# A change to a kernel

A Trainium2 kernel in raw Bass. Each change is traced through the code before it is run; then its result is given, and at the end why.

## The inputs

From the reference program:

~~~python
D_MODEL = 1024
BATCH = 1
SEQ = 512
DEPTH = 1
DEC_BATCH = 8
DEC_SEQ = 4
PAST_LEN = 4096
PAGE_SIZE = 128
RWKV_HEADS = 8
RWKV_HEAD_DIM = 64
RWKV_WIDTH = RWKV_HEADS * RWKV_HEAD_DIM
LORA_W = 64
LORA_A = 64
LORA_V = 32
LORA_G = 128
RWKV_SPLITS = (RWKV_WIDTH, 2 * RWKV_WIDTH, 3 * RWKV_WIDTH, 3 * RWKV_WIDTH + LORA_W, 3 * RWKV_WIDTH + LORA_W + LORA_A)
RWKV_COLS = 3 * RWKV_WIDTH + LORA_W + LORA_A + LORA_G
GN_EPS = RWKV_HEAD_DIM * 1e-5
CONV_WIDTH = 31
CONV_CH = 512
CONV_BUF = CONV_WIDTH - 1
N_MEM = 256
MEM_HEADS = 4
MEM_HEAD_DIM = 128
MEM_WIDTH = MEM_HEADS * MEM_HEAD_DIM
N_BRANCH = 3
OFF_GLU = RWKV_COLS
OFF_Q = OFF_GLU + 2 * CONV_CH
OFF_GATE = OFF_Q + MEM_WIDTH
IN_COLS = OFF_GATE + N_BRANCH * D_MODEL
N_EXPERTS = 128
TOP_K = 8
D_EXPERT = 256
D_SHARED = 256
ROUTED_SCALE = 2.5
MOE_BLOCK = 64
LN_EPS = 1e-5
ALPHA = (2 * DEPTH) ** 0.25
BETA = (8 * DEPTH) ** -0.25
kernel_name = 'rwkv7_conformer_memattn_moe_deepnorm_step'
~~~

The reference program's inputs, by name, type and shape:

~~~text
x_prompt: float32 [1, 512, 1024]
x_sample: float32 [8, 4, 1024]
state_wkv: float32 [1, 8, 8, 64, 64]
state_shift: float32 [1, 8, 1024]
state_conv: float32 [1, 8, 30, 512]
cache_mem_k: float32 [1, 8, 256, 4, 128]
cache_mem_v: float32 [1, 8, 256, 4, 128]
mem_prompt: float32 [1, 256, 1024]
w_in: float32 [1, 1024, 6400]
w_in_vmix: float32 [0, 1024, 32]
mu_shift: float32 [1, 1792]
mu_vmix: float32 [0, 32]
w0: float32 [1, 512]
w_up: float32 [1, 64, 512]
a0: float32 [1, 512]
a_up: float32 [1, 64, 512]
v0: float32 [0, 512]
v_up: float32 [0, 32, 512]
g_up: float32 [1, 128, 512]
k_k: float32 [1, 512]
k_a: float32 [1, 512]
r_k: float32 [1, 8, 64]
lnx_g: float32 [1, 512]
lnx_b: float32 [1, 512]
w_o_a: float32 [1, 512, 1024]
conv_w: float32 [1, 31, 512]
conv_b: float32 [1, 512]
cn_g: float32 [1, 512]
cn_b: float32 [1, 512]
w_o_b: float32 [1, 512, 1024]
w_mem_kv: float32 [1, 1024, 1024]
w_o_c: float32 [1, 512, 1024]
w_out: float32 [1, 1024, 1024]
ln1_g: float32 [1, 1024]
ln1_b: float32 [1, 1024]
ln2_g: float32 [1, 1024]
ln2_b: float32 [1, 1024]
w_router: float32 [1, 1024, 128]
b_router: float32 [1, 128]
w_e1: float32 [1, 128, 1024, 256]
w_e3: float32 [1, 128, 1024, 256]
w_e2: float32 [1, 128, 256, 1024]
w_s1: float32 [1, 1024, 256]
w_s3: float32 [1, 1024, 256]
w_s2: float32 [1, 256, 1024]
~~~

## The kernel

This version passes the check below. Parts that the changes do not touch are left out, as marked.

~~~python
from contextlib import ExitStack
import concourse.bass as bass
from concourse import mybir
F32 = mybir.dt.float32
U32 = mybir.dt.uint32
I32 = mybir.dt.int32
ALU = mybir.AluOpType
ACT = mybir.ActivationFunctionType
AX = mybir.AxisListType
ds = bass.ds
P = 128
D = 1024
KD = D // P
SEQ, BS, TS = 512, 8, 4
SB = TS + 1
NS = BS * SB
NT = SEQ + NS
# ... lines 18 to 40 left out
TILES = [(i * P, P) for i in range(SEQ // P)] + [(SEQ, NS)]
NTT = len(TILES)
# ... lines 43 to 70 left out
        self.arena = self.sb("arena", [P, ARENA])
# ... lines 72 to 89 left out
    def sem(self, name):
        if name not in self.sems:
            self.sems[name] = self.nc.alloc_semaphore(name=name)
        return self.sems[name]
# ... lines 94 to 116 left out
def stage_load(nc, m, io):
# ... lines 118 to 130 left out
    for i, (c0, n) in enumerate(TILES):
        for g in range(2):
            groups.append((s_x[i], 16 if i < NTT - 1 else 16 * (1 + TS), n,
                           [xtok[0:n, i, (4 * g + k) * P:(4 * g + k + 1) * P] for k in range(4)],
                           xT[:, 4 * g:4 * g + 4, c0:c0 + n]))
# ... lines 136 to 327 left out
    up, down, before = m.at(O_UP, KW, SEQ), m.at(O_DOWN, KW, SEQ), cum
# ... lines 329 to 337 left out
    sem = m.sem
# ... lines 339 to 965 left out
    up, down, before = m.at(O_UP, KW, SEQ), m.at(O_DOWN, KW, SEQ), m.at(O_BEFORE, KW, NT)
# ... lines 967 to 983 left out
    sem = m.sem
# ... lines 985 to 1234 left out
    sem = m.sem
# ... lines 1236 to 1238 left out
    I = KD // 2
# ... lines 1240 to 1489 left out
O_HT = O_MERGED + KD * NT
O_INFO = O_HT + KD * NT
O_LN = O_INFO + NTT * NEP * 3
assert O_PLACE + NTT * NEP <= O_MERGED and O_LN + 2 * D <= O_TOP
O_SACT = O_MERGED
O_SSAM = O_SACT + 2 * NT
O_SSIL = O_SSAM + 2 * BS * TS
THIRD = NT // 3
O_REST = O_PLACE + NTT * NEP
O_PICK = O_REST + NTT * NE
assert O_PICK + 3 * NE <= O_MERGED
O_SMALLS = O_LN + 2 * D
assert O_SMALLS + 8 * NTT + 32 <= O_TOP
O_OH = O_TOP + 2 * WEXP
O_GATES = O_OH + 2 * NTT * P
assert O_GATES + 4 <= ARENA
O_XG = 2 * WEXP
O_XTE = O_XG + 2 * D
assert O_XTE + 2 * KD * P <= O_WS[0]
O_YG = O_SSIL + 2 * THIRD
O_HE = O_YG + 2 * D
O_SE = O_HE + DE
O_HTE = O_SE + DE
assert O_HTE + DE <= O_HT
O_RES = O_XTE + 2 * KD * P
O_W2S = O_RES + NTT * D
assert O_W2S + 2 * D <= O_PLACE
ABSENT = 4096.0
MAX_ROUNDS = (BS * TS + SEQ + SLOTS - 1) // SLOTS
NP = NE // 2
EARLY_GROUPS = ((0, 0, 3), (0, 1, 7))
def mix_programs(m, io):
    merged, hT = m.at(O_MERGED, KD, NT), m.at(O_HT, KD, NT)
    wout, xr, z = m.at(O_WOUT, KD, D), m.at(O_XROWS, 2, D), m.at(O_LNZ, 2, D)
    lnp, junk, wr = m.at(O_LN, 2, D), m.at(O_JUNK, D), m.at(O_WR, KD, NE)
    ws = [m.at(o, KD, DE) for o in O_WS]
    sact, ssil = m.at(O_SACT, 2, NT), m.at(O_SSIL, 2, THIRD)
    ssam = m.at(O_SSAM, 2, BS * TS)
    stats, score = m.at(O_MSTAT, NTT, 8), m.at(O_SCORE, NTT, NE)
    place, info, bias = m.at(O_PLACE, NTT, NEP), m.at(O_INFO, NTT, NEP, 3), m.at(O_BR, NE)
    picked, counts, rest = m.at(O_OH, NTT, NE), m.at(O_OH + NTT * NE, NTT, NE), m.at(O_REST, NTT, NE)
    sel, rank, gated = (m.at(O_PICK + x * NE, NE) for x in range(3))
    top8, small = m.at(O_SMALLS, NTT, 8), m.at(O_SMALLS + 8 * NTT, 32)
    xg, yg = m.at(O_XG, 2, D), m.at(O_YG, 2, D)
    xt, onehot = m.at(O_XTE, 2, KD, P), m.at(O_OH, 2, NTT, 2, SLOTS)
    hid, sil, hidT, gates = m.at(O_HE, DE), m.at(O_SE, DE), m.at(O_HTE, 2, P), m.at(O_GATES, 4)
    weights = [m.at(o, 3, 2 * D) for o in O_WEXP]
    w13 = [w[:, 0:2, :].rearrange("p x (c n) -> p x c n", c=KD) for w in weights]
    w2 = [w[:, 2, :].rearrange("p (c n) -> p c n", c=2) for w in weights]
    sem = m.sem
    s_pick, s_pos = sem("experts_picked"), sem("queue_places")
    s_z, s_mean, s_sq = sem("z_product"), sem("z_mean"), sem("z_squares")
    s_var, s_dev, s_h = sem("z_variance"), sem("z_deviation"), sem("h_rows_ready")
    s_ht0, s_hc0, s_rt, s_rc = sem("h_turned"), sem("h_turned_copied"), sem("router_done"), sem("router_copied")
    s_sh, s_ss, s_sa = sem("shared_hidden"), sem("shared_silu"), sem("shared_act")
    s_oh, s_slot, s_idx = sem("one_hot_ready"), sem("slots_found"), sem("slot_indices_ready")
    s_in = [sem(f"rows_gathered_{v}") for v in range(2)]
    s_out = [sem(f"rows_scattered_{v}") for v in range(2)]
    s_t, s_xt = sem("pair_rows_turned"), sem("pair_rows_copied")
    s_gu, s_sil, s_hid = sem("pair_products"), sem("pair_silu"), sem("pair_hidden")
    s_ht, s_hc, s_y = sem("hidden_turned"), sem("hidden_copied"), sem("pair_output")
    s_yv, s_ya = sem("output_scaled_vector"), sem("output_scaled_scalar")
    s_w13 = [sem(f"expert_w13_{v}") for v in range(2)]
    s_w2 = [sem(f"expert_w2_{v}") for v in range(2)]
    s_rounds = sem("rounds_known")
    S = SLOTS
    p_slot, p_turn, p_gu, p_ht, p_y = m.ps[0], m.ps[1:3], m.ps[3], m.ps[4], m.ps[5:7]
    def z_bank(i, h):
        n = TILES[i][1]
        at = HD * h if n <= HD else 0
        return m.ps[2 * (i % 2) + h][at:at + n, :]
    def rounds(eng):
        eng.wait_ge(s_rounds, 1)
        return eng.value_load(m.rounds[0:1, 0:1], min_val=1, max_val=MAX_ROUNDS)
    def sync(sp):
        sp.wait_ge(sem("x_again_1"), 16)
        for e in (2, 3):
            prefetch_expert(sp, m, io, e)
        for i, (c0, n) in enumerate(TILES):
            if i == NTT - 1:
# ... lines 1570 to 1577 stand in the diff
        def load(r, done, v, e):
            sp.wait_ge(s_gu, NP * r + done + 1)
            for t in range(2):
                load_w13(sp, m, io, e + t, 2 * v + t, s_w13[v])
            sp.wait_ge(s_y, NP * r + done + 1)
            for t in range(2):
                load_w2(sp, m, io, e + t, 2 * v + t, s_w2[v])
        with sp.Fori(0, count) as r:
            with sp.Fori(0, NP // 2 - 1) as i:
                for v in range(2):
                    load(r, 2 * i + v, v, 4 * i + 4 + 2 * v)
            with sp.If(r < count - 1):
                for v in range(2):
                    load(r, NP - 2 + v, v, 2 * v)
        res, w2s = m.at(O_RES, NTT, D), m.at(O_W2S, 2, D)
        for i, (c0, n) in enumerate(TILES[:-1]):
            sp.dma_start(res[:, i, :], io["h_rows"][c0:c0 + n, :]).then_inc(sem("h_rows_back"), 16)
        for t in range(TS):
            sp.dma_start(res[t:BS * TS:TS, NTT - 1, :], io["h_rows"][SEQ + 1 + t:NT:SB, :]).then_inc(sem("h_rows_back"), 16)
        sp.dma_start(w2s, io["w_s2"][0].rearrange("(k p) n -> p k n", p=P)).then_inc(sem("shared_down_loaded"), 16)
    def gpsimd(pool):
        pool.memset(score[:, NTT - 1, :], 1.0).then_inc(sem("score_zeroed"), 1)
        for x, name in enumerate(("ln1_g", "ln1_b")):
            pool.dma_start(lnp[:, x, :], io[name][0:1, :].to_broadcast([P, D]))\
                .then_inc(sem("ln1_loaded"), 16)
        pool.wait_ge(sem("tile_merged"), KD)
        for i, (c0, n) in enumerate(TILES):
            if i >= 2:
                pool.wait_ge(s_mean, i - 1)
            if i < NTT - 1:
                pool.dma_start(xr[:, i % 2, :], io["x_prompt"][0, c0:c0 + n, :]).then_inc(sem(f"x_again_{i}"), 16)
            else:
                pool.dma_start(xr[0:NS:SB, i % 2, :], io["state_shift"][0]).then_inc(sem(f"x_again_{i}"), 16)
                for t in range(TS):
                    pool.dma_start(xr[1 + t:NS:SB, i % 2, :], io["x_sample"][:, t, :]).then_inc(sem(f"x_again_{i}"), 16)
        pool.wait_ge(s_mean, NTT)
        pool.wait_ge(sem("h_rows_out_0"), 32)
        for v in range(2):
            pool.dma_start(xg[:, v, :], io["x_prompt"][0, 0:P, :]).then_inc(s_out[v], 16)
        for v in range(2):
            pool.wait_ge(s_out[v], 16)
        pool.wait_ge(sem("h_rows_out_0"), 48)
        pool.wait_ge(sem("h_rows_out_1"), 32)
        def gather(g, v, w):
            pool.wait_ge(s_idx, g + 2)
            pool.wait_ge(s_t, g + 1)
            pool.sem_inc(sem("gathers_begun"), 1)
            pool.indirect_dma_start(xg[:, v, :], None, io["h_rows"][:, :],
                                    bass.IndirectOffsetOnAxis(ap=m.index[:, w, 0:1], axis=0),
                                    bounds_check=NT - 1, oob_is_err=False).then_inc(s_in[v], 16)
        pool.sem_inc(s_t, 2)
        for n in range(AHEAD):
            gather(n, n, n)
        count = rounds(pool)
        with pool.Fori(0, count) as r:
            with pool.Fori(0, NP // 4) as i:
                for u in range(4):
                    n = 4 * i + u
                    gather(NP * r + n + AHEAD, u % 2, (u + AHEAD) % 4)
                    pool.wait_ge(s_yv, NP * r + n + 2)
                    pool.wait_ge(s_ya, NP * r + n + 2)
                    pool.sem_inc(sem("scatters_begun"), 1)
                    pool.indirect_dma_start(io["routed_rows"][:, :],
                                            bass.IndirectOffsetOnAxis(ap=m.index[:, u, 1:2], axis=0),
                                            yg[:, u % 2, :], None,
                                            bounds_check=NT * TOPK - 1, oob_is_err=False).then_inc(s_out[u % 2], 16)
    def tensor(pe):
        def product(i, ks):
            c0, n = TILES[i]
            if i >= 2 and ks[0] == 0:
                pe.wait_ge(s_mean, i - 1)
            for k in ks:
                if i == 0:
                    pe.wait_ge(sem("tile_merged"), k + 1)
                for h in range(2):
                    mm = pe.matmul(z_bank(i, h), merged[:, k, c0:c0 + n], wout[:, k, h * 512:(h + 1) * 512],
                                   start=(k == 0), stop=(k == KD - 1))
            if ks[-1] == KD - 1:
                mm.then_inc(s_z, 1)
        def turn_h(i):
            c0, n = TILES[i]
            pe.wait_ge(s_h, i + 1)
            if i >= 1:
                pe.wait_ge(s_hc0, i)
            for k in range(KD):
                mm = pe.transpose(m.ps[4 + k // 4][:, (k % 4) * n:(k % 4 + 1) * n], z[0:n, i % 2, k * P:(k + 1) * P],
                                  m.ident[0:n, 0:n])
            mm.then_inc(s_ht0, 1)
        def route(i):
            c0, n = TILES[i]
            pe.wait_ge(s_hc0, i + 1)
            if i >= 2:
                pe.wait_ge(s_rc, i - 1)
            for k in range(KD):
                mm = pe.matmul(m.ps[6 + i % 2][0:n, 0:NE], hT[:, k, c0:c0 + n], wr[:, k, :], start=(k == 0), stop=(k == KD - 1))
            mm.then_inc(s_rt, 1)
        def shared_half(x, j, first, bank):
            for k in range(KD):
                mm = pe.matmul(m.ps[bank][:, x * THIRD:(x + 1) * THIRD], ws[x][:, k, j * P:(j + 1) * P],
                               m.arena[:, ds(first + O_HT + k * NT, THIRD)], start=(k == 0), stop=(k == KD - 1))
            return mm
        def shared(x, g):
            j, third, bank = EARLY_GROUPS[g]
            mm = shared_half(x, j, third * THIRD, bank)
            if x == 1:
                mm.then_inc(s_sh, 1)
        def shared_late(j, first, done):
            pe.wait_ge(s_sa, done)
            shared_half(0, j, first, 7)
            shared_half(1, j, first, 7).then_inc(s_sh, 1)
        def find_slots(g, n, v):
            pe.wait_ge(s_oh, g + 1)
            pe.wait_ge(s_idx, g + 1)
            for i in range(NTT):
                mm = pe.matmul(p_slot[:, 0:6], onehot[:, v, i].rearrange("p e s -> p (e s)"),
                               info[:, i, ds(2 * n, 2), :].rearrange("p e x -> p (e x)"), start=(i == 0), stop=(i == NTT - 1))
            mm.then_inc(s_slot, 1)
        def turn(v):
            for c in range(KD):
                mm = pe.transpose(p_turn[c // 4][:, (c % 4) * P:(c % 4 + 1) * P], xg[:, v, c::KD], m.ident[:, :])
            mm.then_inc(s_t, 1)
        first, second = range(KD // 2), range(KD // 2, KD)
        pe.wait_ge(sem("w_out_loaded"), 32)
        product(0, range(KD))
        product(1, range(KD))
        turn_h(0)
        pe.wait_ge(sem("router_loaded"), 16)
        for i in range(2, NTT):
            product(i, first)
            route(i - 2)
            product(i, second)
            turn_h(i - 1)
        route(NTT - 2)
        pe.wait_ge(sem("shared_loaded"), 32)
        pe.wait_ge(s_mean, NTT - 1)
        shared(0, 0)
        turn_h(NTT - 1)
        route(NTT - 1)
        shared(1, 0)
        pe.wait_ge(s_hc0, NTT)
        pe.wait_ge(s_pick, 4)
        pe.matmul(m.ps[4][:, :], m.upper[:, 0, :], picked[:, 0:4, :].rearrange("p a n -> p (a n)"), start=True, stop=False)
        pe.matmul(m.ps[4][:, :], m.ones[:, :], counts[:, 0:4, :].rearrange("p a n -> p (a n)"), start=False, stop=True)\
          .then_inc(s_pos, 1)
        pe.wait_ge(s_pick, NTT)
        pe.matmul(m.ps[5][:, 0:NE], m.upper[:, 0, :], picked[:, 4, :], start=True, stop=False)
        pe.matmul(m.ps[5][:, 0:NE], m.ones[:, :], counts[:, 4, :], start=False, stop=True)
        pe.matmul(m.ps[5][:, NE:2 * NE], m.ones[:, :], counts[:, 4, :], start=True, stop=False)
# ... lines 1726 to 1735 stand in the diff
        pe.wait_ge(s_sa, 1)
        with pe.Fori(0, count) as r:
            with pe.Fori(0, NP // 2) as i:
                for v in range(2):
                    n = 2 * i + v
                    pe.wait_ge(s_w13[v], (64 * NP // 2) * r + 64 * i + 64)
                    pe.wait_ge(s_xt, NP * r + n + 1)
                    for c in range(KD):
                        for t in range(2):
                            mm = pe.matmul(p_gu[t * S:(t + 1) * S, :], xt[:, v, c, t * S:(t + 1) * S],
                                           w13[2 * v + t][:, :, c, :], start=(c == 0), stop=(c == KD - 1))
                    mm.then_inc(s_gu, 1)
                    pe.wait_ge(s_in[1 - v], (16 * NP // 2) * r + 16 * i + 16 * v + 16)
                    turn(1 - v)
                    pe.wait_ge(s_hid, NP * r + n + 1)
                    for j in range(2):
                        mm = pe.transpose(p_ht[:, j * P:(j + 1) * P], hid[:, j::2], m.ident[:, :])
                    mm.then_inc(s_ht, 1)
                    find_slots(NP * r + n + AHEAD, n + AHEAD, v)
                    pe.wait_ge(s_w2[v], (32 * NP // 2) * r + 32 * i + 32)
                    pe.wait_ge(s_hc, NP * r + n + 1)
                    pe.wait_ge(s_yv, NP * r + n + 1)
                    pe.wait_ge(s_ya, NP * r + n + 1)
                    for j in range(2):
                        for h in range(2):
                            for t in range(2):
                                mm = pe.matmul(p_y[h][t * S:(t + 1) * S, :], hidT[:, j, t * S:(t + 1) * S],
                                               w2[2 * v + t][:, j, h * 512:(h + 1) * 512], start=(j == 0), stop=(j == 1))
                    mm.then_inc(s_y, 1)
                    if v == 0:
                        with pe.If((NP // 2) * r + i < 3):
                            shared_late(1, i * THIRD, i + 2)
                    else:
                        with pe.If((NP // 2) * r + i < 4):
                            with pe.If(i > 2):
                                shared_late(0, 2 * THIRD, 5)
    def scalar(act):
        def square(i):
            n = TILES[i][1]
            act.wait_ge(s_mean, i + 1)
            act.activation(junk[0:n, :], z[0:n, i % 2, :], ACT.Square, bias=stats[0:n, i, 3:4], accum_out=stats[0:n, i, 4:5])\
               .then_inc(s_sq, 1)
        def root(i):
            n = TILES[i][1]
            act.wait_ge(s_var, i + 1)
            act.activation(stats[0:n, i, 6:7], stats[0:n, i, 5:6], ACT.Sqrt).then_inc(s_dev, 1)
        def copy_h(i):
            c0, n = TILES[i]
            act.wait_ge(s_ht0, i + 1)
            for g in range(2):
                last = act.activation(hT[:, 4 * g:4 * g + 4, c0:c0 + n],
                                      m.ps[4 + g][:, 0:4 * n].rearrange("p (k n) -> p k n", k=4), ACT.Copy)
            last.then_inc(s_hc0, 1)
        def scores(i):
            n = TILES[i][1]
            act.wait_ge(s_rt, i + 1)
            act.activation(score[0:n, i, :], m.ps[6 + i % 2][0:n, 0:NE], ACT.Sigmoid).then_inc(s_rc, 1)
        def copy_turned(g, v):
            act.wait_ge(s_t, g + 3)
            for x in range(2):
                last = act.activation(xt[:, v, 4 * x:4 * x + 4, :], p_turn[x][:, :].rearrange("p (c s) -> p c s", c=4), ACT.Copy)
            last.then_inc(s_xt, 1)
        for i in range(NTT):
            if i >= 2:
                scores(i - 2)
            if i >= 1:
                copy_h(i - 1)
# ... lines 1803 to 1808 stand in the diff
            act.wait_ge(s_sh, g + 1)
            act.activation(ssil[:, g % 2, :], m.ps[bank][:, 0:THIRD], ACT.Silu).then_inc(s_ss, 1)
        shared_gate(0, 3)
        act.sem_inc(s_ya, 1)
        copy_turned(0, 0)
        shared_gate(1, 7)
        count = rounds(act)
        with act.Fori(0, count) as r:
            with act.Fori(0, NP // 4) as i:
                for u in range(4):
                    n = 4 * i + u
                    act.wait_ge(s_gu, NP * r + n + 1)
                    act.activation(sil, p_gu[:, 0:DE], ACT.Silu).then_inc(s_sil, 1)
                    copy_turned(NP * r + n + 1, 1 - u % 2)
                    act.wait_ge(s_y, NP * r + n + 1)
                    act.wait_ge(s_out[u % 2], (16 * NP // 2) * r + 32 * i + 16 * (u // 2) + 16)
                    act.activation(yg[:, u % 2, 512:D], p_y[1][:, :], ACT.Copy, scale=gates[:, u:u + 1]).then_inc(s_ya, 1)
                    if u == 0:
                        with act.If((NP // 4) * r + i < 2):
                            act.wait_ge(s_sh, 2 * i + 3)
                            act.activation(ssil[:, 0, :], m.ps[7][:, 0:THIRD], ACT.Silu).then_inc(s_ss, 1)
                    if u == 2:
                        with act.If((NP // 4) * r + i < 1):
                            shared_gate(3, 7)
                    if u == 3:
                        with act.If((NP // 4) * r + i < 2):
                            with act.If(i > 0):
                                shared_gate(5, 7)
    def vector(dve):
        slot5 = m.slot[:, 0:S].rearrange("p (a e s) -> p a e s", a=1, e=1).to_broadcast([P, NTT, 2, S])
        def one_hot(n, v):
            at = place[:, :, ds(2 * n, 2)].rearrange("p a (e o) -> p a e o", o=1).to_broadcast([P, NTT, 2, S])
            dve.tensor_tensor(onehot[:, v], slot5, at, ALU.is_equal).then_inc(s_oh, 1)
        def slots_out(g, w):
            dve.wait_ge(s_slot, g + 1)
            for t in range(2):
                rows = slice(t * S, (t + 1) * S)
                dve.tensor_copy(gates[rows, w:w + 1], p_slot[rows, 3 * t + 2:3 * t + 3])
                last = dve.tensor_scalar(m.index[rows, w, :], p_slot[rows, 3 * t:3 * t + 2], FAR, None, ALU.add)
            last.then_inc(s_idx, 1)
        def shared_product(g, j, cols, bank):
            dve.wait_ge(s_ss, g + 1)
            dve.tensor_tensor(sact[:, j, cols], m.ps[bank][:, THIRD:2 * THIRD], ssil[:, g % 2, :], ALU.mult).then_inc(s_sa, 1)
        def third(x):
            return slice(x * THIRD, (x + 1) * THIRD)
        den, scale, rows8 = small[:, 0:NTT], small[:, 8:8 + NTT], small[:, 16:16 + NTT]
        def mean(i):
            n = TILES[i][1]
            x, zi, st = xr[0:n, i % 2, :], z[0:n, i % 2, :], stats[0:n, i, :]
            dve.wait_ge(s_z, i + 1)
            dve.wait_ge(sem(f"x_again_{i}"), 16 if i < NTT - 1 else 16 * (1 + TS))
            if i >= 2:
                dve.wait_ge(sem(f"h_rows_out_{i % 2}"), 16 * (i // 2))
                dve.wait_ge(s_ht0, i - 1)
            for h in range(2):
                cols = slice(h * 512, (h + 1) * 512)
                dve.scalar_tensor_tensor(out=zi[:, cols], in0=x[:, cols], scalar=ALPHA, in1=z_bank(i, h),
                                         op0=ALU.mult, op1=ALU.add, accum_out=st[:, h:h + 1])
            dve.drain()
            dve.tensor_tensor(st[:, 2:3], st[:, 0:1], st[:, 1:2], ALU.add)
            dve.drain()
            dve.tensor_scalar(st[:, 3:4], st[:, 2:3], -1.0 / D, None, ALU.mult).then_inc(s_mean, 1)
        def norm(i):
            n = TILES[i][1]
            zi, st = z[0:n, i % 2, :], stats[0:n, i, :]
            dve.wait_ge(s_sq, i + 1)
            dve.tensor_scalar(st[:, 5:6], st[:, 4:5], 1.0 / D, LN_EPS, ALU.mult, ALU.add).then_inc(s_var, 1)
            dve.scalar_tensor_tensor(out=zi, in0=zi, scalar=st[:, 3:4], in1=lnp[0:n, 0, :], op0=ALU.add, op1=ALU.mult)
            dve.wait_ge(s_dev, i + 1)
            dve.reciprocal(st[:, 7:8], st[:, 6:7])
            dve.drain()
            dve.scalar_tensor_tensor(out=zi, in0=zi, scalar=st[:, 7:8], in1=lnp[0:n, 1, :], op0=ALU.mult, op1=ALU.add)\
               .then_inc(s_h, 1)
        def pick(i):
            dve.wait_ge(s_rc, i + 1)
            dve.tensor_tensor(sel, score[:, i, :], bias, ALU.add)
            dve.drain()
            dve.max(top8[:, i, :], sel)
            dve.drain()
            dve.match_replace(rest[:, i, :], top8[:, i, :], sel, -1e30)
# ... lines 1889 to 2029 left out
def stage_combine(nc, m, io):
# ... lines 2031 to 2034 left out
    sem = m.sem
# ... lines 2036 to 2039 left out
    with nc.Block() as block:
        @block.sync
        def _(sp):
            routed = io["routed_rows"].rearrange("(t k) d -> t k d", k=TOPK)
            for i, (c0, n) in enumerate(TILES[:-1]):
                for x in range(2):
                    sp.dma_start(part[i][:, 4 * x:4 * x + 4, :], routed[c0:c0 + n, 4 * x:4 * x + 4, :])\
# ... lines 2047 to 2053 left out
            for i, (c0, n) in enumerate(TILES):
                sp.wait_ge(s_y, i + 1)
                if i < NTT - 1:
                    sp.dma_start(io["out_y_p"][0, c0:c0 + n, :], z[:, i, :]).then_inc(sem("outputs_written"), 16)
# ... lines 2058 to 2122 left out
            dve.wait_ge(sem("ln2_loaded"), 32)
# ... lines 2124 to 2158 left out
def build(nc):
    io = {n: nc.dram_tensor(f"in_{n}", s, F32, kind="ExternalInput").ap() for n, s in SHAPES.items()}
# ... lines 2161 to 2163 left out
    io["h_rows"] = nc.dram_tensor("h_rows", (NT, D), F32, kind="Internal").ap()
# ... lines 2165 to 2180 left out
~~~

## The check

Each version is built for the chip and then run in the instruction-level simulator with its race detector on. The run must end, and the outputs must be finite and agree with the reference within bounds. A version can fail by a data race, a semaphore race, a deadlock, NaN or inf, wrong values, a read of memory that it has not written, or a refusal by the build. The simulator fills memory that was never written with NaN and refuses most reads of bytes that still belong to an earlier tile.

## Change 1, to the kernel above

~~~diff
--- before.py
+++ after.py
@@ -1570,8 +1570,9 @@
                 sp.wait_ge(s_z, NTT)
                 for e in (0, 1):
                     prefetch_expert(sp, m, io, e)
-            sp.wait_ge(s_h, i + 1)
-            sp.dma_start(io["h_rows"][c0:c0 + n, :], z[0:n, i % 2, :]).then_inc(sem(f"h_rows_out_{i % 2}"), 16)
+            else:
+                sp.wait_ge(s_h, i + 1)
+                sp.dma_start(io["h_rows"][c0:c0 + n, :], z[0:n, i % 2, :]).then_inc(sem(f"h_rows_out_{i % 2}"), 16)
         for x, name in enumerate(("ln2_g", "ln2_b")):
             sp.dma_start(lnp[:, x, :], io[name][0:1, :].to_broadcast([P, D])).then_inc(sem("ln2_loaded"), 16)
         count = rounds(sp)
@@ -1726,10 +1727,10 @@
         pe.matmul(m.ps[5][:, NE:2 * NE], m.ones[:, :], picked[:, 4, :], start=False, stop=True).then_inc(s_pos, 1)
         pe.wait_ge(s_mean, NTT)
         pe.wait_ge(s_rc, NTT - 1)
+        find_slots(0, 0, 0)
         shared(0, 1)
-        find_slots(0, 0, 0)
+        find_slots(1, 1, 1)
         shared(1, 1)
-        find_slots(1, 1, 1)
         count = rounds(pe)
         pe.wait_ge(s_in[0], 16)
         turn(0)
@@ -1803,6 +1804,9 @@
             square(i)
             root(i)
         scores(NTT - 2)
+        act.wait_ge(s_h, NTT)
+        act.dma_start(io["h_rows"][TILES[-1][0]:NT, :], z[0:TILES[-1][1], (NTT - 1) % 2, :])\
+           .then_inc(sem(f"h_rows_out_{(NTT - 1) % 2}"), 16)
         copy_h(NTT - 1)
         scores(NTT - 1)
         def shared_gate(g, bank):
~~~

### Trace

1. Hunks in order.
 - Sync: for i = 4 (c0 = 512, n = 40), `sp.wait_ge(s_h, i + 1)` and the `h_rows` store move into an `else`, so sync runs them only for i = 0..3. The i = 4 trip keeps `wait_ge(s_z, NTT)` and the two prefetches. The ln2 loads into `lnp` follow directly.
 - Tensor: `find_slots(0,0,0)` moves ahead of `shared(0,1)`, and `find_slots(1,1,1)` ahead of `shared(1,1)`. Touched: `m.ps[0]`, `m.ps[7]`, `s_oh`, `s_idx`, `s_slot`, `s_sh`.
 - Scalar: after `scores(3)`, a wait for `s_h` >= 5 and a DMA of `z[0:40, 0, :]` into `h_rows[512:552]`, adding 16 to `h_rows_out_0`.

2. Sync by hand. Trip i = 0 waits `s_h` >= 1 and stores tile 0; i = 2 waits for 3; i = 3 waits for 4 and stores tile 3. Trip i = 4 now waits only `s_z` >= 5, then calls `prefetch_expert` for 0 and 1. The removed wait was `s_h` >= 5. What did it guard besides the store? The next sync instructions are `sp.dma_start(lnp[:, x, :], io[name]...)` for `ln2_g` and `ln2_b`, which write `lnp` over all 128 partitions.

3. Who still reads `lnp`? `norm(i)` on the vector engine reads `lnp[0:n, 0, :]` in its first `scalar_tensor_tensor` and `lnp[0:n, 1, :]` in the one that ends `.then_inc(s_h, 1)`. For i = 4 these read partitions 0..39 of both rows, and the fifth `s_h` increment marks their end. The ln1 values come from the gpsimd loads into the same `lnp = m.at(O_LN, 2, D)`.

4. Does any remaining sync wait place the ln2 loads after `norm(4)`? The strongest waits are `s_h` >= 4, which covers `norm(3)`, and `s_z` >= 5. The latter is raised by the last matmul of `product(4, second)`. `mean(4)` itself begins with `dve.wait_ge(s_z, i + 1)`, that is 5, and `norm(4)` follows through `s_mean`, `s_sq`, `s_var` and `s_dev`. So `s_z` = 5 comes before both reads, not after. `rounds(sp)` stands after the loads. The body of `prefetch_expert` is left out; its call sites show weight loads only, and it served experts 2 and 3 before any `s_h`, so no printed line orders it behind `norm(4)`.

5. Could the queue provide the order? The Trainium skill's DMA page says that DMA engines do not wait on semaphores; waits happen on the issuing sequencer. Prefetches queued earlier therefore order nothing against the vector engine. The ln2 writes and `norm(4)`'s reads are unordered. If the write lands early, tile 4 is normalised with ln2 parameters; either way the accesses race.

6. Scalar's new store. Can its wait hang? `norm(4)` needs `s_sq` and `s_dev` at 5, both issued in the loop by `square(4)` and `root(4)` before this wait. `copy_h(4)` already depended on `s_ht0` = 5, hence on `turn_h(4)` and `s_h` = 5, so the wait adds no cycle. A DMA from the scalar queue between SBUF and DRAM is legal.

7. `h_rows_out_0` counts 16 (tile 0), 32 (tile 2), 48 (tile 4). Can tile 4's increment meet `mean(4)`'s wait for 32? The store waits for `s_h` = 5, which lies after `mean(4)`, so no. Pool's wait for 32 follows `s_mean` = 5, by which time 32 has been reached; its wait for 48 needs all three stores. Gathers follow that, so reads of `h_rows` remain covered.

8. Tensor reorder: can `find_slots(1)` now wait on something that needs `shared(1,1)`? The second `s_sh` is consumed by `shared_gate(1, 7)`, which scalar issues after `copy_turned(0, 0)`. That waits for `s_t` = 3, so for `turn(0)`, which tensor issues after `find_slots(1)` in both versions. A vector dependence of slot 1 on that gate would have been a cycle already. The vector body is left out, but this chain rules that dependence out.

9. Banks: `p_slot` is `m.ps[0]`, last used by `z_bank(4, 0)` and freed by `wait_ge(s_mean, NTT)`. `shared(·,1)` uses bank 7, freed by `s_rc` >= 4. The reorder mixes no groups within one bank.

10. Weighing: the only fault found is the ln2 overwrite of `lnp`, unordered with `norm(4)` on every schedule. Wrong values are possible behind it, but the race detector should meet the conflicting accesses first. The forecast is a data race on `lnp`.

Verdict before the run: it fails with a data race (chance of passing: 4 in 100).

### Result

The version failed with a data race.

~~~text
RaceCondition: Single-core race (core 0)
READ(arena) without proper synchronization with prior op WRITE(arena) that updates ln2_loaded to 16, but this READ only waited on ln2_loaded >= 0. The prior op is SDMA packets on HWDGE queue of SP (qSPDynamicHW) engines 0,1,2,3,4,5,6,7,8,9,10,11,12,13,14,15 (#169 on engine 0).
Prior Instruction I-2462 :  SP DMACopy out=[dt.float32@arena_set+36230:[[51976, 128], [1, 1024]]] in=[dt.float32@in_ln2_g_set:[[0, 128], [1, 1024]]] queue=qSPDynamicHW mode=Copy oob_is_err=True cce_op=AluOpType.bypass single_packet=False ant_dge_precooked=True  update:S[ln2_loaded]+=16
Current Instruction I-8287 : DVE TensorScalarPtr out=[dt.float32@arena_set+14656:[[51976, 40], [1, 1024]]] in=[dt.float32@arena_set+14656:[[51976, 40], [1, 1024]], dt.float32@arena_set+23053:[[51976, 40], [1, 1]], dt.float32@arena_set+36230:[[51976, 40], [1, 1024]]] op0=AluOpType.add reverse0=False op1=AluOpType.mult reverse1=False apply_transpose=False is_tensor_scalar_addr=False is_scalar_tensor_tensor=True is_tensor_tensor_scan=False negate_second_output=False 
~~~

## Trying a fix

Steps 2 to 5 found this: I-2462, the `ln2_g` load at arena+36230, is unordered with I-8287, the 40-partition read in `norm(4)`. The `ln2_b` row is exposed alike. A repair must restore sync's wait for `s_h` >= 5 before both loads; the store can stay on scalar.

~~~diff
--- before.py
+++ after.py
@@ -1574,4 +1574,5 @@
                 sp.wait_ge(s_h, i + 1)
                 sp.dma_start(io["h_rows"][c0:c0 + n, :], z[0:n, i % 2, :]).then_inc(sem(f"h_rows_out_{i % 2}"), 16)
+        sp.wait_ge(s_h, NTT)
         for x, name in enumerate(("ln2_g", "ln2_b")):
             sp.dma_start(lnp[:, x, :], io[name][0:1, :].to_broadcast([P, D])).then_inc(sem("ln2_loaded"), 16)
~~~

The fifth `s_h` increment sits on the last `lnp` read of `norm(4)`, so both ln2 writes follow both reads. Sync held the same wait at this point before the change, after both prefetches, so no new cycle arises. The scalar store follows `mean(4)`, which waited for 32 on `h_rows_out_0`, so its increment is ordered. The remaining risk is a hidden fault of the scalar store or the tensor reorder in left-out vector lines; it looks small. Chance of passing: 92 in 100.

The patched version passed the check.

The patched version passed in the simulator; it was not run on a chip. The patch cures the fault: the wait stands ahead of both ln2 loads and orders them behind the reads in `norm(4)`. It adds no order beyond that need. The scalar store and the `find_slots` reorder stay; the pass accepts them together, and no run tested either alone. The try's sentence that a repair must restore sync's wait is too strict: any order that puts both loads behind the reads in `norm(4)` would do, for example issuing them from scalar after its own wait for `s_h` >= 5, which no run tested.

## Why change 1 failed

Deciding rule, from the code and the message: an overwrite must be ordered behind every reader of the old contents, here the reads in `norm(4)` on another engine. Before the change, sync's wait in the last trip, meant for the store, also protected `lnp`.

A chip has the same hazard: the Trainium skill's overview says that engines run in parallel, synchronise only through semaphores, and that unsynchronised access to one memory is a real hazard.

The trace in hindsight. The forecast was right. Steps 2 to 4 decided it, and they hold. The failing run settles step 4's doubt about the unprinted `prefetch_expert`: nothing in it ordered the loads behind `norm(4)`. Steps 6 to 9, on scalar's store, its counts and the reordered `find_slots`, raised no fault; the patched version keeps those edits, so the check accepts them together. Step 8 covered an unprinted vector body by a chain through `shared_gate(1, 7)` and `turn(0)`, and the pass agrees with it.

To carry over. When a store moves to another engine and takes its semaphore wait along, check which later instructions on the old engine relied on that wait, especially loads that overwrite a buffer which the awaited work still reads.
